# A change to a kernel

A Trainium2 kernel in raw Bass. Each change is traced through the code before it is run; then its result is given, and at the end why.

## The inputs

From the reference program:

~~~python
D_MODEL = 1024
BATCH = 1
SEQ = 256
DEPTH = 2
HEAD_DIM = 64
CONV_CH = D_MODEL // 4
FOX_HEADS = (D_MODEL // 4) // HEAD_DIM
DIL_HEADS = (D_MODEL // 2) // HEAD_DIM
FOX_W = FOX_HEADS * HEAD_DIM
DIL_W = DIL_HEADS * HEAD_DIM
CONV_K = 31
DIL_CONFIGS = ((128, 1), (512, 4), (2048, 16))
BLK = 128
ROPE_THETA = 10000.0
D_FF = 2816
ALPHA = (2 * DEPTH) ** 0.25
BETA = (8 * DEPTH) ** -0.25
LN_EPS = 1e-5
FORGET_BIAS_CENTER = 3.0
IN_WIDTHS = (CONV_CH, CONV_CH, FOX_W, FOX_W, FOX_W, FOX_HEADS, DIL_W, DIL_W, DIL_W)
IN_COLS = sum(IN_WIDTHS)
SPLIT_POINTS = tuple(int(v) for v in np.cumsum(IN_WIDTHS)[:-1])
kernel_name = "hymba_style_conv_fox_dilated_deepnorm"
_drawn_inputs = setup_inputs
def setup_inputs(seed: int = 0) -> dict:
    key = jax.random.key(seed)
    ks = jax.random.split(key, 12)
    f32 = jnp.float32
    x = jax.random.normal(ks[0], (BATCH, SEQ, D_MODEL), f32)
    w_in = jax.random.normal(ks[1], (DEPTH, D_MODEL, IN_COLS), f32) * D_MODEL ** -0.5
    w_o = jax.random.normal(ks[2], (DEPTH, D_MODEL, D_MODEL), f32) * (D_MODEL ** -0.5) * BETA
    forget_bias = FORGET_BIAS_CENTER + 0.5 * jax.random.normal(ks[3], (DEPTH, FOX_HEADS), f32)
    conv_w = jax.random.normal(ks[4], (DEPTH, CONV_K, CONV_CH), f32) * CONV_K ** -0.5
    conv_b = 0.02 * jax.random.normal(ks[5], (DEPTH, CONV_CH), f32)
    conv_ln_g = 1.0 + 0.02 * jax.random.normal(ks[6], (DEPTH, CONV_CH), f32)
    conv_ln_b = 0.02 * jax.random.normal(ks[7], (DEPTH, CONV_CH), f32)
    ffn_w_in = jax.random.normal(ks[8], (DEPTH, 2, D_MODEL, 2 * D_FF), f32) * D_MODEL ** -0.5
    ffn_w_out = jax.random.normal(ks[9], (DEPTH, 2, D_FF, D_MODEL), f32) * (D_FF ** -0.5) * BETA
    ln_g = 1.0 + 0.02 * jax.random.normal(ks[10], (DEPTH, 3, D_MODEL), f32)
    ln_b = 0.02 * jax.random.normal(ks[11], (DEPTH, 3, D_MODEL), f32)
    return {"x": x, "w_in": w_in, "w_o": w_o, "forget_bias": forget_bias,
            "conv_w": conv_w, "conv_b": conv_b, "conv_ln_g": conv_ln_g,
            "conv_ln_b": conv_ln_b, "ffn_w_in": ffn_w_in, "ffn_w_out": ffn_w_out,
            "ln_g": ln_g, "ln_b": ln_b}
def setup_inputs(seed=0):
    import zlib
    import numpy as np
    out = dict(_drawn_inputs(seed))
    spreads = {}
    factors = {'conv_b': 8.0, 'conv_ln_g': 22.221, 'conv_ln_b': 22.446, 'forget_bias': 26.488}
    for name, (base, spread) in spreads.items():
        noise = np.random.default_rng([zlib.crc32(name.encode()), seed]).standard_normal(out[name].shape)
        drawn = base * np.exp(spread * noise) if base else spread * noise
        out[name] = __import__('jax').numpy.asarray(drawn.astype(out[name].dtype))
    for name, factor in factors.items():
        out[name] = (out[name] * factor).astype(out[name].dtype)
    return out
~~~

## The kernel

This version passes the check below. Parts that the changes do not touch are left out, as marked.

~~~python
from contextlib import ExitStack
import numpy as np
import concourse.bass as bass
from concourse import mybir
F32 = mybir.dt.float32
F32R = mybir.dt.float32r
ALU = mybir.AluOpType
ACT = mybir.ActivationFunctionType
AX = mybir.AxisListType
P = 128
SEQ, D, DEPTH = 256, 1024, 2
T = SEQ // P
KT = D // P
BANK = 512
HALVES = D // BANK
HD = 64
CONV_CH, FOX_H, DIL_H, CONV_K = 256, 4, 8, 31
CB = CONV_CH // P
D_FF = 2816
CHUNK = 256
NCH = D_FF // CHUNK
ALPHA = (2 * DEPTH) ** 0.25
SCALE = (0.5, 1.0, 0.5)
EPS = 1e-5
MASKED = -(2.0 ** 100)
COL_CONV, COL_FQK, COL_FV = 0, 512, 1024
COL_CQ = COL_FV + FOX_H * HD + FOX_H
COL_CK, COL_CV = COL_CQ + DIL_H * HD, COL_CQ + 2 * DIL_H * HD
FVF = FOX_H * HD + FOX_H
FFN_UNITS = 3 * NCH
MIX_UNITS = 15
BASE = {0: 0, 1: FFN_UNITS, 2: FFN_UNITS + MIX_UNITS}
UNITS = 2 * FFN_UNITS + MIX_UNITS
RING = 3
# ... lines 35 to 71 stand in the diff
    inv = (1.0 / (np.float32(10000.0) ** (np.arange(0, HD, 2, dtype=np.float32) / np.float32(HD)))).astype(np.float32)
    ang = (pos[:, None] * inv[None, :]).astype(np.float32)
# ... lines 74 to 76 left out
    q, k = np.arange(SEQ)[:, None], np.arange(SEQ)[None, :]
    causal = k <= q
    count = (causal & (q - k <= 128)).astype(int) + (causal & ((q - k) % 4 == 0)) + (causal & ((q - k) % 16 == 0))
# ... lines 80 to 84 left out
    after = tri((q > k).astype(np.float32))
# ... lines 86 to 88 left out
def trunk(nc, x, w_in, w_o, ffn_in, ffn_out, ln_gb, conv_wb, rows, consts, out):
    with ExitStack() as ctx:
        def sb(name, shape, dt=F32):
            return ctx.enter_context(nc.sbuf_tensor(name, shape, dt))
        def sem(name):
            return ctx.enter_context(nc.semaphore(name))
        raw = sb("raw", [P, RING, SLOT])
# ... lines 96 to 100 left out
        yT_hi = sb("yT_hi", [P, KT, SEQ], F32R)
# ... lines 102 to 118 left out
        conv_u = sb("conv_u", [P, T, CONV_CH])
# ... lines 120 to 128 left out
        cv = sb("cv", [P, T, DIL_H * HD])
        fqT = sb("fqT", [P, FOX_H // 2, SEQ])
        fkT = sb("fkT", [P, FOX_H // 2, SEQ])
        fv = sb("fv", [P, T, FOX_H * HD])
        fz = sb("fz", [P, T, FOX_H])
        fe = sb("fe", [P, T, FOX_H])
        fl = sb("fl", [P, T, FOX_H])
        lf = sb("lf", [P, T, FOX_H])
        lg = sb("lg", [P, FOX_H, CAUSAL])
        prob = sb("prob", [P, 4, CAUSAL])
# ... lines 139 to 141 left out
        rden = sb("rden", [P, 2, T])
        bank = [ctx.enter_context(nc.psum_tensor(f"bank{i}", [P, BANK], F32)) for i in range(4)]
        ybank = [ctx.enter_context(nc.psum_tensor(f"ybank{i}", [P, BANK], F32)) for i in range(4)]
        at, view = 0, []
        for width in (P, P, P, CAUSAL, 2 * CAUSAL, T * 32, T * 64):
            view.append(cst[:, at:at + width])
            at += width
        ident, ones, tri_le, tri_after, masks, cos_t, sin_t = view
# ... lines 150 to 153 left out
        fbias = small[:, 2 * CONV_CH:2 * CONV_CH + FOX_H]
        per = {}
        def counted(name, n):
            s = sem(name)
            per[name] = n
            return s
# ... lines 160 to 162 left out
        unit_used = counted("unit_used", UNITS)
# ... lines 164 to 170 left out
        hT_psum = counted("hT_psum", 2)
        hT_hi_done = counted("hT_hi_done", 2 * NCH)
# ... lines 173 to 179 stand in the diff
        var_ready = counted("var_ready", 3 * T + T)
        rstd_ready = counted("rstd_ready", 3 * T + T)
# ... lines 182 to 187 left out
        proj_done = counted("proj_done", 6 * T)
        egate_ready = counted("egate_ready", T)
        u_ready = counted("u_ready", T)
        rope_mul = counted("rope_mul", 2 * T)
        rope_ready = counted("rope_ready", 2 * T)
        cv_ready = counted("cv_ready", T)
        fv_ready = counted("fv_ready", T)
        fz_ready = counted("fz_ready", T)
        lf_ready = counted("lf_ready", 1)
        fe_ready = counted("fe_ready", 1)
        fl_ready = counted("fl_ready", 2)
        lg_ready = counted("lg_ready", 1)
        uT_psum = counted("uT_psum", 1)
# ... lines 201 to 206 left out
        cln_ready = counted("cln_ready", T)
# ... lines 208 to 210 left out
        yaT_ready = counted("yaT_ready", 1)
        s_done = counted("s_done", HEADS)
# ... lines 213 to 220 stand in the diff
        y_hi_done = counted("y_hi_done", HEADS // 2)
        y_ready = counted("y_ready", HEADS // 2)
# ... lines 223 to 232 left out
        def count(s, l, k):
            return l * per[s.name] + k
# ... lines 235 to 240 left out
        def _(eng):
# ... lines 242 to 251 left out
            def load_ffn_in(l, w, u_static, u, half, c):
                wait_slot(l, u)
                s = u_static % RING
                for g in range(2):
                    dst = raw[:, s, 0:UNIT].rearrange("p (k g n) -> p k g n", k=4, g=2)[:, :, g, :]
                    src = ffn_in_v[bass.ds(2 * l + w, 1), g, :, 4 * half:4 * half + 4, bass.ds(c * CHUNK, CHUNK)]
                    eng.dma_start(dst, src.rearrange("a p k n -> (a p) k n")).then_inc(raw_loaded[s], 16)
            def load_ffn_out(l, w, u_static, u, c):
                wait_slot(l, u)
                s = u_static % RING
                for j in range(2):
                    dst = raw[:, s, 0:UNIT].rearrange("p (k n) -> p k n", k=2)[:, j, :]
                    src = ffn_out_v[bass.ds(2 * l + w, 1), :, bass.ds(2 * c + j, 1), :]
                    eng.dma_start(dst, src.rearrange("a p k n -> (a p) (k n)")).then_inc(raw_loaded[s], 16)
# ... lines 266 to 280 left out
            def load_unit(l, u, view, source):
                wait_slot(l, BASE[1] + u)
                k = source.shape[1] // 2
                for j in range(2):
                    eng.dma_start(view[:, j * k:j * k + k, :], source[:, j * k:j * k + k, :])\
                       .then_inc(raw_loaded[u % RING], 16)
            def mixer(l):
# ... lines 288 to 299 stand in the diff
                        eng.dma_start(small[:, :], rows[bass.ds(l, 1), 0, :].broadcast_to([P, rows.shape[2]]))\
                           .then_inc(small_loaded, 16)
                        eng.dma_start(cwb[:, :, :].rearrange("p c k -> p (c k)"),
                                      conv_wb[bass.ds(l, 1)].rearrange("a p n -> (a p) n")).then_inc(small_loaded, 16)
                for u, (k0, _) in WO_KT.items():
                    view = raw[:, u % RING, 0:UNIT].rearrange("p (k n) -> p k n", k=2)
# ... lines 306 to 310 left out
            def load_pieces(u):
                src = ffn_in[0, 0].rearrange("(k p) (g n) -> p k g n", p=P, g=2)
                for k in range(4):
                    dst = raw[:, u, k * BANK:(k + 1) * BANK].rearrange("p (g n) -> p g n", g=2)
                    eng.dma_start(dst, src[:, 4 * u + k, :, 0:CHUNK]).then_inc(piece_loaded[4 * u + k], 16)
# ... lines 316 to 328 left out
        def _(eng):
            def wait_unit(l, u):
                eng.wait_ge(lo_done, unit_count(l, u) + RING)
            def frees(first, signal):
                if signal is not None:
                    first.then_inc(signal, 1)
            def transposes(dst, blocks, last_unit=None):
                for n, blk in enumerate(blocks):
                    m = eng.transpose(dst[:, n * P:(n + 1) * P], blk, ident)
                    if n == 0:
                        frees(m, last_unit)
                return m
# ... lines 341 to 353 left out
            def project(dst, slot, half, t, width=BANK, kts=4, last_unit=None, parts=("hi", "lo"),
                        ks=None, onto=False):
                wh = w_hi[:, slot, 0:kts * width].rearrange("p (k n) -> p k n", k=kts)
                wl = w_lo[:, slot, 0:kts * width].rearrange("p (k n) -> p k n", k=kts)
                tok = slice(t * P, (t + 1) * P)
                for k in ks or range(kts):
                    kk = kts * half + k
                    if "hi" in parts:
                        m = eng.matmul(dst, xT_hi[:, kk, tok], wh[:, k, :], start=kk == 0 and not onto, stop=False,
                                       skip_group_check=onto)
                        if k == 0:
                            frees(m, last_unit)
                        m = eng.matmul(dst, xT_hi[:, kk, tok], wl[:, k, :], start=False, stop=False,
                                       skip_group_check=onto)
                    if "lo" in parts:
                        m = eng.matmul(dst, xT_lo[:, kk, tok], wh[:, k, :], start=False, stop=kk == KT - 1,
                                       skip_group_check=onto)
                return m
# ... lines 372 to 455 left out
            def ffn(l, w):
# ... lines 457 to 471 left out
                def gate_up(c, last_unit=None):
# ... lines 473 to 475 left out
                    if last_unit is not None:
                        gate_up_T(s[2], 0, 0, last_unit)
                        gate_up_T(s[2], 0, 1).then_inc(unit_used, 1)
                        hidden_T(l, w)
                    else:
                        gate_up_wide(s[2], 0, 0)
                        gate_up_wide(s[2], 0, 1).then_inc(unit_used, 1)
# ... lines 483 to 488 left out
                def chunk(c, last_unit=None):
# ... lines 490 to 493 left out
                    out_product(s[1], hT[0], 1).then_inc(unit_used, 1)
# ... lines 495 to 503 left out
                out_product(s[1], hT[0], 1, halves=(1,)).then_inc(unit_used, 1)
                out_product(s[2], hT[1], 1, ends=y_done)
# ... lines 506 to 516 stand in the diff
                        .then_inc(convT_psum, 1)
                    return
                fox = p >= DIL_H // 2
                n = p - fox * DIL_H // 2
                qs, ks = (fqT, fkT) if fox else (qT, kT)
# ... lines 522 to 531 left out
                for i in range(2 if fox else 0):
                    h = 2 * n + i
                    eng.wait_ge(lg_ready, count(lg_ready, l, 1))
                    eng.matmul(bank[i][:, 0:P], tri_le, lg[:, h, 0:P], start=False, stop=False, skip_group_check=True)
                    eng.matmul(bank[i][:, P:2 * P], ones, lg[:, h, 0:P], start=False, stop=False,
                               skip_group_check=True)
# ... lines 538 to 566 stand in the diff
                        m = eng.matmul(bank[3][i * HD:(i + 1) * HD, toks], v[:, t, (n + i) * HD:(n + i + 1) * HD],
                                       probT[:, i, cols], start=t == 0, stop=t == 1)
                m.then_inc(pv_done, 1)
            def project_T(slot, half, m, last_unit=None):
                wh = w_hi[:, slot, 0:UNIT].rearrange("p (k n) -> p k n", k=4)
                wl = w_lo[:, slot, 0:UNIT].rearrange("p (k n) -> p k n", k=4)
                dst, cols = ybank[m // 2][:, (m % 2) * SEQ:(m % 2 + 1) * SEQ], slice(m * P, (m + 1) * P)
                for k in range(4):
                    kk = 4 * half + k
                    e = eng.matmul(dst, wh[:, k, cols], xT_hi[:, kk, :], start=kk == 0 and m % 2 == 0, stop=False,
                                   skip_group_check=True)
                    if k == 0:
                        frees(e, last_unit)
                    eng.matmul(dst, wh[:, k, cols], xT_lo[:, kk, :], start=False, stop=False, skip_group_check=True)
                    e = eng.matmul(dst, wl[:, k, cols], xT_hi[:, kk, :], start=False, stop=kk == KT - 1,
                                   skip_group_check=True)
                return e
            def fill(l, u, t, half):
                s, part = u % RING, (u, t, half)
# ... lines 586 to 611 stand in the diff
                    yT = yT_hi[:, k0:k0 + 2, :], yT_lo[:, k0:k0 + 2, :]
                    m = out_product(s, yT, t, ends=y_done if u == 14 else None, halves=(half,),
                                    last_unit=unit_used if u == 11 and first else None)
                    if u < 14 and last:
                        m.then_inc(unit_used, 1)
            def rotated_T(l, which, last_unit):
                for n in which:
                    eng.wait_ge(rope_ready, count(rope_ready, l, n + 1))
                    if n == 1:
                        eng.wait_ge(uT_ready, count(uT_ready, l, 1))
                    if n >= 2:
                        eng.wait_ge(qkT_ready, count(qkT_ready, l, n - 1))
                    transposes(bank[3 - n % T], [qk[:, n % T, p * P:(p + 1) * P] for p in range(4)],
                               last_unit if n % T == 0 else None).then_inc(qk_psum, 1)
            def mixer(l):
                b = BASE[1]
                for t in range(T):
# ... lines 629 to 632 left out
                    if t == T - 1:
                        m.then_inc(unit_used, 1)
                    else:
# ... lines 636 to 668 stand in the diff
                        if lagged and i in (1, 2):
# ... lines 670 to 675 stand in the diff
            open_sums()
            eng.wait_ge(cst_loaded, 16)
# ... lines 678 to 680 left out
                ffn(l, 1)
        @block.scalar
# ... lines 683 to 689 stand in the diff
            def pieces_hi(u):
                for k in range(4):
                    cols = slice(k * BANK, (k + 1) * BANK)
                    eng.wait_ge(piece_loaded[4 * u + k], 16)
                    eng.activation(w_hi[:, u, cols], raw[:, u, cols], ACT.Copy)\
                       .then_inc(piece_hi if k < 3 else hi_done, 1)
            def stage_hi(l, j, tiles):
                for t in tiles:
                    for h in range(HALVES):
                        eng.wait_ge(xT_psum, count(xT_psum, l, 4 * j + 2 * t + h + 1))
                        eng.activation(xT_hi[:, 4 * h:4 * h + 4, t * P:(t + 1) * P],
                                       bank[2 + h][:, :].rearrange("p (k n) -> p k n", k=4), ACT.Copy)\
                           .then_inc(xT_hi_done, 1)
            def begin_sum(l, j, t):
# ... lines 704 to 711 stand in the diff
                    eng.wait_ge(xn_ready, count(xn_ready, l, 4 * j + 2 * t + h + 1))
                    eng.activation(ybank[2 * t + h][:, :], xn[:, t, h * BANK:(h + 1) * BANK], ACT.Copy,
                                   scale=ALPHA / SCALE[j]).then_inc(sum_begun, 1)
# ... lines 715 to 717 left out
            def halves_out(l, w, f, c, j):
                eng.wait_ge(gu_done, count(gu_done, l, f * T + j + 1 + c * T))
                eng.wait_ge(h_ready, count(h_ready, l, f * T + c * T))
                eng.activation(gate[:, j, :], bank[2 * j][:, 0:SEQ], ACT.Copy).then_inc(gate_copied, 1)
                eng.wait_ge(hT_ready, count(hT_ready, l, f + c))
                eng.activation(hid[:, j, :], bank[2 * j + 1][:, 0:SEQ], ACT.Copy).then_inc(up_copied, 1)
# ... lines 724 to 730 left out
            def hidden_hi(l, b, f, c, buf=0):
                eng.wait_ge(h_ready, count(h_ready, l, (f + 1) * T + c * T))
                if buf == 0:
                    eng.wait_ge(unit_used, unit_count(l, b + 3 * c + 1 + RING))
                eng.activation(hT[buf][0], hid[:, :, :], ACT.Copy).then_inc(hT_hi_done, 1)
            def ffn(l, w):
                b, f = BASE[2 * w], w * NCH
                first, last = l == w == 0, l == DEPTH - 1 and w == 1
# ... lines 739 to 776 left out
            def mixer(l):
                b = BASE[1]
                stage_hi(l, 1, (0,))
                split_hi(l, b, 2)
                stage_hi(l, 1, (1,))
                for t in range(T):
                    eng.wait_ge(proj_done, count(proj_done, l, t + 1))
# ... lines 784 to 807 stand in the diff
                def exponent(p, i):
                    h = 2 * p + i
                    eng.wait_ge(mx_ready, count(mx_ready, l, h + 1))
                    for t, cols in enumerate((slice(0, P), slice(P, CAUSAL))):
# ... lines 812 to 829 stand in the diff
                        if kind == "pair":
                            exponent(p, i)
                        if s == FQ_STEP:
# ... lines 833 to 848 stand in the diff
                    if s == CONV_SLOT + 1:
# ... lines 850 to 861 stand in the diff
            eng.dma_start(cst[:, 0:EARLY], consts[:, 0:EARLY]).then_inc(cst_loaded, 16)
# ... lines 863 to 868 left out
        @block.vector
# ... lines 870 to 876 stand in the diff
            def pieces_lo(u):
                for k in range(4):
                    cols = slice(k * BANK, (k + 1) * BANK)
# ... lines 880 to 894 left out
            def layer_norm(l, j, next_unit):
                def step(t, k):
                    return count(ln_step, l, 5 * (T * j + t) + k)
                for t in range(T):
                    for h in range(HALVES):
                        eng.wait_ge(y_done, count(y_done, l, HALVES * (T * j + t) + h + 1))
                        eng.bn_stats(stats[:, t, h, :], ybank[2 * t + h][:, :]).then_inc(ln_step, 1)
                    wait_apart(ln_step, step(t, 2), t)
                    eng.bn_aggr(mv[:, t, :], stats[:, t, :, :].rearrange("p a b -> p (a b)")).then_inc(ln_step, 1)
                    eng.wait_ge(ln_step, step(t, 3))
# ... lines 905 to 975 left out
            def gated_conv_input(l, t):
                eng.wait_ge(egate_ready, count(egate_ready, l, t + 1))
                eng.tensor_tensor(conv_u[:, t, :], bank[t][:, 0:CONV_CH], egate[:, t, :], ALU.mult)\
                   .then_inc(u_ready, 1)
            def rope(l, n):
                t, src = n % T, ybank[n]
                eng.wait_ge(proj_done, count(proj_done, l, T + n + 1))
                if n > 0:
                    eng.wait_ge(rope_ready, count(rope_ready, l, n))
                eng.tensor_tensor(rope_c[:, :].rearrange("p (g e) -> p g e", e=32),
                                  src[:, :].rearrange("p (g e) -> p g e", e=32),
                                  cos_t[:, t:t + 1, :].broadcast_to([P, 2 * DIL_H, 32]), ALU.mult)
                halves = dict(h=DIL_H, s=2)
                swapped = src[:, :].rearrange("p (h s e) -> p h s e", **halves)[:, :, ::-1, :]
                sin4 = sin_t[:, t, :].rearrange("p (h s e) -> p h s e", h=1, s=2).broadcast_to([P, DIL_H, 2, 32])
                eng.tensor_tensor(rope_s[:, :].rearrange("p (h s e) -> p h s e", **halves), swapped, sin4, ALU.mult)\
                   .then_inc(rope_mul, 1)
                if n >= T:
# ... lines 994 to 1001 stand in the diff
                        src, w = uT[:, cb, k:k + SEQ], cwb[:, cb, k:k + 1]
                        if k == 0:
                            eng.tensor_scalar(acc[:, cb, :], src, w, cwb[:, cb, CONV_K:CONV_K + 1], ALU.mult, ALU.add)\
                               .then_inc(conv_step, 1)
                        else:
                            eng.wait_ge(conv_step, count(conv_step, l, CB * (k - 1) + cb + 1))
                            eng.scalar_tensor_tensor(acc[:, cb, :], src, w, acc[:, cb, :], ALU.mult, ALU.add)\
                               .then_inc(conv_step, 1)
            def conv_norm_first(l):
                src = bank[0]
                eng.wait_ge(convT_psum, count(convT_psum, l, 1))
                for t in range(T):
                    eng.bn_stats(stats[:, t, 0, :], src[:, t * CONV_CH:(t + 1) * CONV_CH]).then_inc(cln_step, 1)
# ... lines 1015 to 1017 left out
                for t in range(T):
                    eng.wait_ge(cln_step, count(cln_step, l, T + t + 1))
                    eng.tensor_scalar(vareps[:, t:t + 1], mv[:, t, 1:2], EPS, None, ALU.add).then_inc(var_ready, 1)
                    eng.scalar_tensor_tensor(ya[:, t, :], src[:, t * CONV_CH:(t + 1) * CONV_CH], mv[:, t, 0:1], conv_g,
                                             ALU.subtract, ALU.mult).then_inc(cln_step, 1)
                for t in range(T):
                    eng.wait_ge(rstd_ready, count(rstd_ready, l, RSTD_CONV + t + 1))
# ... lines 1025 to 1039 stand in the diff
                    at = slice(CAUSAL * (h >= DIL_H) + cols.start, CAUSAL * (h >= DIL_H) + cols.stop)
                    e = eng.tensor_tensor_reduce(masked[:, h % 2, cols], bank[h % 2][:, cols], masks[:, at], 1.0,
                                                 3.0e38, ALU.add, ALU.min, negmax[:, h % 2, t:t + 1])
                e.then_inc(mx_ready, 1)
# ... lines 1044 to 1056 stand in the diff
                    eng.wait_ge(y_hi_done, count(y_hi_done, l, pair + 1))
                    eng.tensor_tensor(yT_lo[:, Y_KT[pair], :], bank[3][:, 0:SEQ], yT_hi[:, Y_KT[pair], :].bitcast(F32),
                                      ALU.subtract).then_inc(y_ready, 1)
            def mixer(l):
                b = BASE[1]
                eng.wait_ge(setup_done, 1)
                split_lo(l, b, 2)
# ... lines 1064 to 1117 stand in the diff
            eng.memset(uT[:, :, 0:CONV_K - 1], 0.0)
            for l in range(DEPTH):
# ... lines 1120 to 1165 left out
~~~

## The check

Each version is built for the chip and then run in the instruction-level simulator with its race detector on. The run must end, and the outputs must be finite and agree with the reference within bounds. A version can fail by a data race, a semaphore race, a deadlock, NaN or inf, wrong values, a read of memory that it has not written, or a refusal by the build. The simulator fills memory that was never written with NaN and refuses most reads of bytes that still belong to an earlier tile. The race detector takes semaphore waits and drains, with what follows from them, as order. Queue order serves between TensorE's matmuls and transposes, except in the row-tile case below; on another engine it does not order a compute instruction's write after an earlier compute instruction's read, whatever the distance. It also counts as data races, when nothing orders them, two engines on one PSUM bank and 32-partition quadrant, reads included; two matmuls from different row tiles of one tiling mode into one bank and quadrant; and two Pool instructions in which different Q7 cores both read or both write the same 16 partitions, the cores being counted from each operand's start partition. A wait on an engine's compute instruction covers its earlier compute instructions. Most reads of SBUF or PSUM bytes last written under another tensor's name are refused, padding included.

## Change 1, to the kernel above

~~~diff
--- before.py
+++ after.py
@@ -35,37 +35,37 @@
 UNIT = 4 * BANK
 SLOT = KT * FVF
 assert UNITS % RING == 0 and all(b % RING == 0 for b in BASE.values()) and SLOT >= UNIT
-SLOTS = [("pair", 0), ("pair", 1), ("pair", 2), ("pair", 3), ("pair", 4), ("conv", 0), ("pair", 5)]
+SLOTS = [("pair", 0), ("pair", 1), ("pair", 2), ("pair", 3), ("pair", 4), ("pair", 5), ("conv", 0)]
 CONV_SLOT = SLOTS.index(("conv", 0))
 STEPS = len(SLOTS) + 1
 HEADS = DIL_H + FOX_H
 PAIRS = HEADS // 2
-FILL = {0: ([(8, 0, 0), (8, 0, 1), (8, 1, 0), (8, 1, 1)], [], [], []),
-        1: ([(9, 0, 0)], [(9, 0, 1)], [(9, 1, 0)], []),
-        2: ([(9, 1, 1)], [(10, 0, 0)], [(10, 0, 1)], []),
-        3: ([(10, 1, 0)], [(10, 1, 1)], [(11, 1, 0)], []),
-        4: ([(11, 1, 1)], [(11, 0, 0)], [(11, 0, 1)], []),
+FILL = {0: ([(9, 0, 0), (9, 0, 1), (9, 1, 0)], [], [], []),
+        1: ([(9, 1, 1)], [], [(10, 0, 0)], []),
+        2: ([(10, 0, 1)], [(10, 1, 0)], [(10, 1, 1)], []),
+        3: ([], [(11, 1, 0)], [(11, 1, 1)], []),
+        4: ([(11, 0, 0)], [(11, 0, 1)], [], []),
         5: ([(12, 0, 0)], [(12, 0, 1)], [(12, 1, 0)], []),
-        6: ([(12, 1, 1)], [(13, 0, 0)], [(13, 0, 1)], []),
-        7: ([], [(13, 1, 0)], [], [(13, 1, 1), (14, 0, 0), (14, 0, 1), (14, 1, 0), (14, 1, 1)])}
+        6: ([], [], [], [(12, 1, 1)]),
+        7: ([(13, 0, 0), (13, 0, 1)], [(13, 1, 0), (13, 1, 1), (14, 0, 0), (14, 0, 1), (14, 1, 0), (14, 1, 1)], [], [])}
 ORDER = [part for step in range(STEPS) for group in FILL[step] for part in group]
-FIRST = {u: next(p for p in ORDER if p[0] == u) for u in range(8, 15)}
-LAST = {u: [p for p in ORDER if p[0] == u][-1] for u in range(8, 15)}
-HI_AT = {0: 10, 1: 11, 3: 12, 4: 13, 5: 14, 6: 15}
-FV_STEP, FL_STEP, LG_STEP, FQ_STEP = 1, 2, 3, 3
-BEGIN_AT = {2: 1, 4: 0}
-WO_KT = {11: (4, 5), 12: (6, 7), 13: (0, 1), 14: (2, 3)}
+FIRST = {u: next(p for p in ORDER if p[0] == u) for u in range(9, 15)}
+LAST = {u: [p for p in ORDER if p[0] == u][-1] for u in range(9, 15)}
+HI_AT = {0: 11, 2: 12, 4: 13, 5: 14, 6: 15}
+FQ_STEP = 3
+BEGIN_AT = {1: 1, 3: 0}
+WO_KT = {11: (4, 5), 12: (6, 7), 13: (2, 3), 14: (0, 1)}
 Y_KT = (4, 5, 6, 7, 2, 3)
 RSTD_AT, RSTD_CONV = (0, 4, 6), 2
 EARLY = P
 CAUSAL = 3 * P
 TAPS_AT = {}
 _tap = 1
-for _where, _n in [(("unit", 5), 5), (("unit", 6), 6), (("unit", 7), 7)] + \
-        [(("step", s), n) for s, n in enumerate((4, 1, 1, 2, 4))]:
+for _where, _n in [(("unit", 4), 3), (("unit", 6), 3), (("unit", 8), 5), (("unit", 9), 3)] + \
+        [(("step", s), n) for s, n in enumerate((3, 1, 4, 1, 4, 3))]:
     TAPS_AT[_where] = range(_tap, _tap + _n)
     _tap += _n
-assert len(ORDER) == 28 and len(TAPS_AT) == 8
+assert len(ORDER) == 24
 assert sum(len(r) for r in TAPS_AT.values()) == CONV_K - 1
 def consts_array():
     pos = np.arange(SEQ, dtype=np.float32)
@@ -173,7 +173,6 @@
         hT_ready = counted("hT_ready", 2 * NCH)
         sum_open = sem("sum_open")
         zeros_ready = sem("zeros_ready")
-        fv_zeroed = counted("fv_zeroed", T)
         sum_begun = counted("sum_begun", 3 * T * HALVES)
         y_done = counted("y_done", 3 * T * HALVES)
         ln_step = counted("ln_step", 3 * T * 5)
@@ -213,8 +212,7 @@
         mx_ready = counted("mx_ready", HEADS)
         exp_done = counted("exp_done", HEADS)
         rden_done = counted("rden_done", HEADS)
-        p_even = counted("p_even", PAIRS)
-        p_odd = counted("p_odd", PAIRS)
+        p_ready = counted("p_ready", HEADS)
         pT_psum = counted("pT_psum", HEADS)
         pT_ready = counted("pT_ready", HEADS)
         pv_done = counted("pv_done", PAIRS)
@@ -288,12 +286,12 @@
                 w_l = w_in_v[bass.ds(l, 1)].rearrange("a p k n -> (a p) k n")
                 o_l = w_o_v[bass.ds(l, 1)].rearrange("a p k n -> (a p) k n")
                 for g, col in enumerate((COL_CONV, COL_CQ, COL_CK, COL_CV, COL_FQK)):
-                    if col == COL_FQK:
+                    if col == COL_CV:
                         load_gb(l, 1)
-                        view = raw[:, 8 % RING, :].rearrange("p (k n) -> p k n", k=KT)
-                        load_unit(l, 8, view, w_l[:, :, COL_FV:COL_FV + FVF])
+                        view = raw[:, 6 % RING, :].rearrange("p (k n) -> p k n", k=KT)
+                        load_unit(l, 6, view, w_l[:, :, COL_FV:COL_FV + FVF])
                     for half in range(2):
-                        u = 2 * g + half + (col == COL_FQK)
+                        u = 2 * g + half + (g >= 3)
                         view = raw[:, u % RING, 0:UNIT].rearrange("p (k n) -> p k n", k=4)
                         load_unit(l, u, view, w_l[:, 4 * half:4 * half + 4, col:col + BANK])
                     if g == 0:
@@ -506,11 +504,10 @@
             def scores(l, s):
                 kind, p = SLOTS[s]
                 if s == 0:
-                    eng.wait_ge(cv_ready, count(cv_ready, l, T))
+                    eng.wait_ge(fv_ready, count(fv_ready, l, T))
+                    eng.wait_ge(fz_ready, count(fz_ready, l, T))
                 elif SLOTS[s - 1][0] == "pair":
                     eng.wait_ge(mx_ready, count(mx_ready, l, 2 * SLOTS[s - 1][1] + 2))
-                else:
-                    eng.wait_ge(cln_ready, count(cln_ready, l, T))
                 if kind == "conv":
                     eng.wait_ge(conv_step, count(conv_step, l, CB * CONV_K))
                     transposes(bank[0], [acc[:, cb, t * P:(t + 1) * P] for t in range(T) for cb in range(CB)])\
@@ -538,29 +535,24 @@
                     eng.matmul(bank[i][:, P:CAUSAL], tri_le, lg[:, h, P:CAUSAL], start=False, stop=True,
                                skip_group_check=True).then_inc(s_done, 1)
             def conv_y_T(l):
-                eng.wait_ge(pT_ready, count(pT_ready, l, 2 * PAIRS - 2))
+                eng.wait_ge(pT_ready, count(pT_ready, l, 2 * PAIRS))
                 eng.wait_ge(ya_ready, count(ya_ready, l, 1))
                 transposes(bank[2], [yb[:, t, cb * P:(cb + 1) * P] for cb in range(CB) for t in range(T)])\
                     .then_inc(yaT_psum, 1)
             def probs_T(l, p, i):
                 h = 2 * p + i
-                if i == 0:
-                    eng.wait_ge(p_even, count(p_even, l, p + 1))
-                else:
-                    eng.wait_ge(p_odd, count(p_odd, l, p + 1))
+                eng.wait_ge(p_ready, count(p_ready, l, h + 1))
                 if h > 0:
                     eng.wait_ge(pT_ready, count(pT_ready, l, h))
-                if p == PAIRS - 1:
-                    eng.wait_ge(yaT_ready, count(yaT_ready, l, 1))
                 transposes(bank[2], [prob[:, h % 4, j * P:(j + 1) * P] for j in range(3)]).then_inc(pT_psum, 1)
             def values(l, p):
                 eng.wait_ge(pT_ready, count(pT_ready, l, 2 * p + 2))
                 if p > 0:
                     eng.wait_ge(y_ready, count(y_ready, l, p))
                 if p >= DIL_H // 2:
-                    eng.wait_ge(fv_ready, count(fv_ready, l, T))
                     v, n = fv, 2 * p - DIL_H
                 else:
+                    eng.wait_ge(cv_ready, count(cv_ready, l, T))
                     v, n = cv, 2 * p
                 for t, (cols, toks) in enumerate(((slice(0, SEQ), slice(0, SEQ)), (slice(SEQ, CAUSAL), slice(P, SEQ)))):
                     for i in range(2):
@@ -586,26 +578,18 @@
                 first, last = part == FIRST[u], part == LAST[u]
                 if first:
                     wait_unit(l, BASE[1] + u)
-                if u == 8:
-                    if first:
-                        eng.wait_ge(fv_zeroed, count(fv_zeroed, l, T))
-                    m = project(ybank[2 + t][:, 0:FVF], s, 0, t, FVF, KT, ks=range(4 * half, 4 * half + 4), onto=True)
-                    if half == 1:
-                        m.then_inc(proj_done, 1)
-                elif u in (9, 10):
-                    if u == 9 and first:
-                        eng.wait_ge(rope_mul, count(rope_mul, l, T))
-                    m = project_T(s, u - 9, 2 * t + half, unit_used if u == 9 and first else None)
+                if u in (9, 10):
+                    m = project_T(s, u - 9, 2 * t + half)
                     if u == 10 and half == 1:
                         m.then_inc(proj_done, 1)
                     elif last:
                         m.then_inc(unit_used, 1)
                 else:
                     if first:
-                        if u == 13:
+                        if u == 14:
                             eng.wait_ge(yaT_ready, count(yaT_ready, l, 1))
                         else:
-                            eng.wait_ge(y_ready, count(y_ready, l, {11: 2, 12: 4, 14: 6}[u]))
+                            eng.wait_ge(y_ready, count(y_ready, l, {11: 2, 12: 4, 13: 6}[u]))
                     if u == 11 and half == 0:
                         eng.wait_ge(sum_begun, count(sum_begun, l, 4 + (2 if t == T - 1 else 4)))
                     k0 = WO_KT[u][0]
@@ -636,33 +620,34 @@
                         wait_unit(l, b + 1)
                     eng.wait_ge(xT_ready, count(xT_ready, l, 4 + 2 * t + 2))
                     project(bank[t][:, :], 1, 1, t).then_inc(proj_done, 1)
-                for g, dst in enumerate((ybank[0:2], ybank[2:4], bank[0:2]), 1):
-                    if g == 3:
-                        eng.wait_ge(u_ready, count(u_ready, l, T))
+                def halves(u, dst, last_unit=None, between=None):
                     for half in range(2):
-                        u = 2 * g + half
-                        wait_unit(l, b + u)
+                        wait_unit(l, b + u + half)
                         for t in range(T):
-                            m = project(dst[t][:, :], u % RING, half, t,
-                                        last_unit=unit_used if g == 1 and half == t == 0 else None)
+                            m = project(dst[t][:, :], (u + half) % RING, half, t,
+                                        last_unit=last_unit if half == t == 0 else None)
                             if half == 1:
                                 m.then_inc(proj_done, 1)
                         if half == 0:
                             m.then_inc(unit_used, 1)
-                        if g == 3 and half == 0:
-                            rotated_T(l, range(2, 4), None)
-                    if g == 1:
-                        eng.wait_ge(u_ready, count(u_ready, l, T))
-                        transposes(bank[2], [conv_u[:, t, cb * P:(cb + 1) * P] for cb in range(CB) for t in range(T)],
-                                   unit_used).then_inc(uT_psum, 1)
-                    elif g == 2:
-                        rotated_T(l, range(2), unit_used)
+                            if between is not None:
+                                between()
+                def conv_input_T():
+                    eng.wait_ge(u_ready, count(u_ready, l, T))
+                    transposes(bank[2], [conv_u[:, t, cb * P:(cb + 1) * P] for cb in range(CB) for t in range(T)])\
+                        .then_inc(uT_psum, 1)
+                halves(2, ybank[0:2], unit_used, conv_input_T)
+                halves(4, ybank[2:4], unit_used)
+                rotated_T(l, range(2), unit_used)
+                wait_unit(l, b + 6)
+                for t in range(T):
+                    project(bank[t][:, 0:FVF], 6 % RING, 0, t, FVF, KT).then_inc(proj_done, 1)
+                eng.wait_ge(rope_mul, count(rope_mul, l, 2 * T))
+                halves(7, ybank[2:4], unit_used, lambda: rotated_T(l, range(2, 4), None))
                 eng.wait_ge(setup_done, 1)
                 for s in range(STEPS):
                     if s < len(SLOTS):
                         scores(l, s)
-                    if s == CONV_SLOT + 1:
-                        conv_y_T(l)
                     groups = FILL[s]
                     lagged = s > 0 and SLOTS[s - 1][0] == "pair"
                     for i in range(4):
@@ -670,6 +655,8 @@
                             probs_T(l, SLOTS[s - 1][1], i - 1)
                         if lagged and i == 3:
                             values(l, SLOTS[s - 1][1])
+                        if s == CONV_SLOT + 1 and i == 1:
+                            conv_y_T(l)
                         for part in groups[i]:
                             fill(l, *part)
             eng.sem_inc(unit_used, RING - 1)
@@ -683,7 +670,7 @@
         def _(eng):
             def split_hi(l, b, u, c=0):
                 s = (b + u) % RING
-                width = SLOT if b == BASE[1] and u == 8 and isinstance(c, int) else UNIT
+                width = SLOT if b == BASE[1] and u == 6 and isinstance(c, int) else UNIT
                 eng.wait_ge(raw_loaded[s], slot_load(l, b + u, c))
                 eng.wait_ge(unit_used, unit_count(l, b + u + 3 * c))
                 eng.activation(w_hi[:, s, 0:width], raw[:, s, 0:width], ACT.Copy).then_inc(hi_done, 1)
@@ -704,8 +691,7 @@
                 if j == 1 and t == 0:
                     eng.wait_ge(qkT_ready, count(qkT_ready, l, 2 * T + 2))
                 elif j == 1:
-                    eng.wait_ge(fv_ready, count(fv_ready, l, T))
-                    eng.wait_ge(fz_ready, count(fz_ready, l, T))
+                    eng.wait_ge(cv_ready, count(cv_ready, l, T))
                 elif l == j == 0:
                     eng.wait_ge(sum_open, 1)
                 for h in range(HALVES):
@@ -784,24 +770,40 @@
                     eng.activation(egate[:, t, :], bank[t][:, CONV_CH:2 * CONV_CH], ACT.Sigmoid)\
                        .then_inc(egate_ready, 1)
                     split_hi(l, b, 3 + t)
-                split_hi(l, b, 5)
                 eng.wait_ge(uT_psum, count(uT_psum, l, 1))
                 eng.activation(uT[:, :, CONV_K - 1:], bank[2][:, :].rearrange("p (c n) -> p c n", c=CB), ACT.Copy)\
                    .then_inc(uT_ready, 1)
+                split_hi(l, b, 5)
                 split_hi(l, b, 6)
                 split_hi(l, b, 7)
-                for n in range(2 * T):
+                def rotated_out(n):
                     t = n % T
-                    if n == T:
-                        split_hi(l, b, 8)
                     eng.wait_ge(qk_psum, count(qk_psum, l, n + 1))
                     dst = (qT, kT)[n // T]
                     eng.activation(dst[:, :, t * P:(t + 1) * P], bank[3 - t][:, :].rearrange("p (k n) -> p k n", k=4),
                                    ACT.Copy, scale=-HD ** -0.5 if n < T else 1.0).then_inc(qkT_ready, 1)
+                rotated_out(0)
+                rotated_out(1)
+                split_hi(l, b, 8)
+                for t in range(T):
+                    eng.wait_ge(proj_done, count(proj_done, l, 3 * T + t + 1))
+                    eng.activation(fv[:, t, :], bank[t][:, 0:FOX_H * HD], ACT.Copy).then_inc(fv_ready, 1)
                 split_hi(l, b, 9)
-                for t in range(T):
-                    eng.wait_ge(proj_done, count(proj_done, l, 3 * T + t + 1))
-                    eng.activation(cv[:, t, :], bank[t][:, :], ACT.Copy).then_inc(cv_ready, 1)
+                eng.wait_ge(fe_ready, count(fe_ready, l, 1))
+                eng.activation(fl[:, :, :], fe[:, :, :], ACT.Exp).then_inc(fl_ready, 1)
+                eng.wait_ge(fl_ready, count(fl_ready, l, 1))
+                eng.activation(fl[:, :, :], fl[:, :, :], ACT.Ln, bias=1.0).then_inc(fl_ready, 1)
+                rotated_out(2)
+                rotated_out(3)
+                split_hi(l, b, 10)
+                eng.wait_ge(lf_ready, count(lf_ready, l, 1))
+                for h in range(FOX_H):
+                    for t, cols in enumerate((slice(0, P), slice(P, CAUSAL))):
+                        e = eng.activation(lg[:, h, cols], tri_after[:, cols], ACT.Copy, scale=lf[:, t, h:h + 1])
+                e.then_inc(lg_ready, 1)
+                for t in range(T):
+                    eng.wait_ge(proj_done, count(proj_done, l, 4 * T + t + 1))
+                    eng.activation(cv[:, t, :], ybank[2 + t][:, :], ACT.Copy).then_inc(cv_ready, 1)
                 def probs_out(p, i):
                     eng.wait_ge(pT_psum, count(pT_psum, l, 2 * p + i + 1))
                     eng.activation(probT[:, i, :], bank[2][:, 0:CAUSAL], ACT.Copy).then_inc(pT_ready, 1)
@@ -812,18 +814,9 @@
                         e = eng.activation(prob[:, h % 4, cols], masked[:, i, cols], ACT.Exp, scale=-1.0,
                                            bias=negmax[:, i, t:t + 1], accum_out=den[:, i, t:t + 1])
                     e.then_inc(exp_done, 1)
-                def normalise_even(p):
-                    h = 2 * p
-                    eng.wait_ge(rden_done, count(rden_done, l, h + 1))
-                    for t, cols in enumerate((slice(0, P), slice(P, CAUSAL))):
-                        e = eng.activation(prob[:, h % 4, cols], prob[:, h % 4, cols], ACT.Copy,
-                                           scale=rden[:, 0, t:t + 1])
-                    e.then_inc(p_even, 1)
                 for s in range(STEPS):
                     kind, p = SLOTS[s] if s < len(SLOTS) else ("none", 0)
                     lagged = s > 0 and SLOTS[s - 1][0] == "pair"
-                    if s in BEGIN_AT and BEGIN_AT[s] == 0:
-                        begin_sum(l, 1, 0)
                     for i in range(2):
                         if lagged:
                             probs_out(SLOTS[s - 1][1], i)
@@ -833,16 +826,12 @@
                             eng.wait_ge(proj_done, count(proj_done, l, 5 * T + i + 1))
                             eng.activation((fqT, fkT)[i][:, :, :], ybank[i][:, :].rearrange("p (k n) -> p k n", k=2),
                                            ACT.Copy, scale=(-HD ** -0.5, 1.0)[i]).then_inc(qkT_ready, 1)
-                        if s == FV_STEP:
-                            eng.wait_ge(proj_done, count(proj_done, l, 4 * T + i + 1))
-                            eng.activation(fv[:, i, :], ybank[2 + i][:, 0:FOX_H * HD], ACT.Copy).then_inc(fv_ready, 1)
-                    if s == FL_STEP:
-                        eng.wait_ge(fe_ready, count(fe_ready, l, 1))
-                        eng.activation(fl[:, :, :], fe[:, :, :], ACT.Exp).then_inc(fl_ready, 1)
-                        eng.wait_ge(fl_ready, count(fl_ready, l, 1))
-                        eng.activation(fl[:, :, :], fl[:, :, :], ACT.Ln, bias=1.0).then_inc(fl_ready, 1)
-                    if kind == "pair":
-                        normalise_even(p)
+                    if s in BEGIN_AT:
+                        begin_sum(l, 1, BEGIN_AT[s])
+                    if lagged:
+                        pair = SLOTS[s - 1][1]
+                        eng.wait_ge(pv_done, count(pv_done, l, pair + 1))
+                        eng.activation(yT_hi[:, Y_KT[pair], :], bank[3][:, 0:SEQ], ACT.Copy).then_inc(y_hi_done, 1)
                     if s == CONV_SLOT:
                         eng.wait_ge(cln_ready, count(cln_ready, l, T))
                         eng.activation(yb[:, :, :], ya[:, :, :], ACT.Silu).then_inc(ya_ready, 1)
@@ -850,12 +839,6 @@
                         eng.wait_ge(yaT_psum, count(yaT_psum, l, 1))
                         eng.activation(yT_hi[:, 0:CB, :], bank[2][:, :].rearrange("p (k n) -> p k n", k=CB), ACT.Copy)\
                            .then_inc(yaT_hi_done, 1)
-                    if s in BEGIN_AT and BEGIN_AT[s] == 1:
-                        begin_sum(l, 1, 1)
-                    if lagged:
-                        pair = SLOTS[s - 1][1]
-                        eng.wait_ge(pv_done, count(pv_done, l, pair + 1))
-                        eng.activation(yT_hi[:, Y_KT[pair], :], bank[3][:, 0:SEQ], ACT.Copy).then_inc(y_hi_done, 1)
                     if s in HI_AT:
                         split_hi(l, b, HI_AT[s])
                 split_hi(l, b, 16)
@@ -870,7 +853,7 @@
         def _(eng):
             def split_lo(l, b, u, c=0):
                 s = (b + u) % RING
-                width = SLOT if b == BASE[1] and u == 8 and isinstance(c, int) else UNIT
+                width = SLOT if b == BASE[1] and u == 6 and isinstance(c, int) else UNIT
                 eng.wait_ge(hi_done, count(hi_done, l, b + u + 1 + 3 * c))
                 eng.tensor_tensor(w_lo[:, s, 0:width], raw[:, s, 0:width], w_hi[:, s, 0:width].bitcast(F32),
                                   ALU.subtract).then_inc(lo_done, 1)
@@ -994,8 +977,6 @@
                     eng.wait_ge(qk_psum, count(qk_psum, l, n - T + 1))
                 eng.wait_ge(rope_mul, count(rope_mul, l, n + 1))
                 eng.tensor_tensor(qk[:, n % T, :], rope_c[:, :], rope_s[:, :], ALU.add).then_inc(rope_ready, 1)
-                if n >= T:
-                    eng.memset(src[:, 0:FVF], 0.0).then_inc(fv_zeroed, 1)
             def taps(l, which):
                 for k in which:
                     for cb in range(CB):
@@ -1025,15 +1006,17 @@
                     eng.wait_ge(cln_step, count(cln_step, l, 2 * T + t + 1))
                     eng.scalar_tensor_tensor(ya[:, t, :], ya[:, t, :], rstd[:, t:t + 1], conv_b, ALU.mult, ALU.add)\
                        .then_inc(cln_ready, 1)
+            def gate_sums(l):
+                for t in range(T):
+                    eng.wait_ge(fv_ready, count(fv_ready, l, t + 1))
+                    eng.tensor_tensor(fz[:, t, :], bank[t][:, FOX_H * HD:FVF], fbias, ALU.add).then_inc(fz_ready, 1)
+                eng.wait_ge(fz_ready, count(fz_ready, l, T))
+                eng.scalar_tensor_tensor(fe[:, :, :], fz[:, :, :], -1.0, fz[:, :, :], ALU.mult, ALU.min)\
+                   .then_inc(fe_ready, 1)
             def log_gates(l):
                 eng.wait_ge(fl_ready, count(fl_ready, l, 2))
                 eng.scalar_tensor_tensor(lf[:, :, :], fz[:, :, :], 0.0, fl[:, :, :], ALU.min, ALU.subtract)\
                    .then_inc(lf_ready, 1)
-                eng.wait_ge(lf_ready, count(lf_ready, l, 1))
-                for h in range(FOX_H):
-                    for t, cols in enumerate((slice(0, P), slice(P, CAUSAL))):
-                        e = eng.tensor_scalar(lg[:, h, cols], tri_after[:, cols], lf[:, t, h:h + 1], None, ALU.mult)
-                e.then_inc(lg_ready, 1)
             def mask_and_max(l, h):
                 eng.wait_ge(s_done, count(s_done, l, h + 1))
                 for t, cols in enumerate((slice(0, P), slice(P, CAUSAL))):
@@ -1044,13 +1027,12 @@
             def inverse(l, h):
                 eng.wait_ge(exp_done, count(exp_done, l, h + 1))
                 eng.reciprocal(rden[:, h % 2, :], den[:, h % 2, :]).then_inc(rden_done, 1)
-            def normalise_odd(l, p):
-                h = 2 * p + 1
+            def normalise(l, h):
                 eng.wait_ge(rden_done, count(rden_done, l, h + 1))
                 for t, cols in enumerate((slice(0, P), slice(P, CAUSAL))):
-                    e = eng.tensor_scalar(prob[:, h % 4, cols], prob[:, h % 4, cols], rden[:, 1, t:t + 1], None,
+                    e = eng.tensor_scalar(prob[:, h % 4, cols], prob[:, h % 4, cols], rden[:, h % 2, t:t + 1], None,
                                           ALU.mult)
-                e.then_inc(p_odd, 1)
+                e.then_inc(p_ready, 1)
             def y_split_lo(l, s):
                 if s >= 2 and SLOTS[s - 2][0] == "pair":
                     pair = SLOTS[s - 2][1]
@@ -1064,54 +1046,49 @@
                 for t in range(T):
                     gated_conv_input(l, t)
                     split_lo(l, b, 3 + t)
-                split_lo(l, b, 5)
-                rope(l, 0)
-                rope(l, 1)
-                split_lo(l, b, 6)
                 eng.wait_ge(small_loaded, count(small_loaded, l, 32))
                 eng.wait_ge(uT_ready, count(uT_ready, l, 1))
                 taps(l, range(1))
-                taps(l, TAPS_AT["unit", 5])
+                taps(l, TAPS_AT["unit", 4])
+                split_lo(l, b, 5)
+                rope(l, 0)
+                split_lo(l, b, 6)
+                rope(l, 1)
+                taps(l, TAPS_AT["unit", 6])
                 split_lo(l, b, 7)
                 rope(l, 2)
-                taps(l, TAPS_AT["unit", 6][:2])
                 rope(l, 3)
-                taps(l, TAPS_AT["unit", 6][2:])
                 split_lo(l, b, 8)
-                taps(l, TAPS_AT["unit", 7])
+                gate_sums(l)
+                taps(l, TAPS_AT["unit", 8])
                 split_lo(l, b, 9)
+                log_gates(l)
+                taps(l, TAPS_AT["unit", 9])
+                split_lo(l, b, 10)
                 for s in range(STEPS):
                     kind, p = SLOTS[s] if s < len(SLOTS) else ("none", 0)
+                    y_split_lo(l, s)
                     if kind == "pair":
                         mask_and_max(l, 2 * p)
                         mask_and_max(l, 2 * p + 1)
-                    y_split_lo(l, s)
                     if s == CONV_SLOT:
                         conv_norm_first(l)
-                    if s - 1 in HI_AT:
+                    if s - 1 in HI_AT and s < CONV_SLOT:
                         split_lo(l, b, HI_AT[s - 1])
                     step_taps = TAPS_AT.get(("step", s), ())
                     if kind == "pair":
                         inverse(l, 2 * p)
+                        normalise(l, 2 * p)
                         taps(l, step_taps[:1])
                         inverse(l, 2 * p + 1)
-                        normalise_odd(l, p)
+                        normalise(l, 2 * p + 1)
                         taps(l, step_taps[1:])
-                    if s == FV_STEP:
-                        for t in range(T):
-                            eng.wait_ge(fv_ready, count(fv_ready, l, t + 1))
-                            eng.tensor_tensor(fz[:, t, :], ybank[2 + t][:, FOX_H * HD:FVF], fbias, ALU.add)\
-                               .then_inc(fz_ready, 1)
-                        eng.wait_ge(fz_ready, count(fz_ready, l, T))
-                        eng.scalar_tensor_tensor(fe[:, :, :], fz[:, :, :], -1.0, fz[:, :, :], ALU.mult, ALU.min)\
-                           .then_inc(fe_ready, 1)
-                    if s == LG_STEP:
-                        log_gates(l)
                     if s == CONV_SLOT + 1:
+                        split_lo(l, b, 14)
                         eng.wait_ge(yaT_hi_done, count(yaT_hi_done, l, 1))
                         eng.tensor_tensor(yT_lo[:, 0:CB, :], bank[2][:, :].rearrange("p (k n) -> p k n", k=CB),
                                           yT_hi[:, 0:CB, :].bitcast(F32), ALU.subtract).then_inc(yaT_ready, 1)
-                y_split_lo(l, STEPS)
+                        split_lo(l, b, 15)
                 layer_norm(l, 1, BASE[2] + 1)
             eng.sem_inc(lo_done, RING)
             eng.memset(hid[:, :, :], 0.0).then_inc(zeros_ready, 1)
~~~

### Trace

**Step 1, inventory.**
- Constants: SLOTS puts conv last (CONV_SLOT 6). Unit 8 leaves FILL; HI_AT, BEGIN_AT, WO_KT and TAPS_AT change.
- Semaphores: fv_zeroed, p_even and p_odd go; p_ready (12) comes.
- Loads: the 2080-wide forget/value unit becomes unit 6 in slot 0, cv becomes units 7 and 8, and load_gb(l,1) moves earlier.
- TensorE: fv goes to bank[0:2], cv to ybank[2:4]. Waits change in scores, probs_T, values and fill. conv_y_T moves to step 7, i == 1.
- ScalarE: new evacuation order, lg built here, normalise_even gone, begin_sum moved.
- VectorE: memset gone, gate_sums before the steps, all normalising here, new split order.

**Step 2, counts and shapes.** The taps are 3+3+5+3 = 14 before the steps and 3+1+4+1+4+3 = 16 in steps 0..5, together 30 = CONV_K-1. All six tap steps are pairs, so none is skipped. ORDER has 3+2+3+2+2+3+1+8 = 24 parts.
proj_done: conv 1-2, q 3-4, k 5-6, fv 7-8, cv 9-10, fqk 11-12. ScalarE waits 3T+t+1 = 7,8 for fv, 4T+t+1 = 9,10 for cv and 5T+i+1 = 11,12 for fqk; all match. Unit 6 loads eight k-tiles of 260, and both splits use width SLOT at u == 6.

**Step 3, is every unit freed once?** The first matmul of halves(2) frees unit 1, and its half 0 frees unit 2. halves(4) frees 3 and 4, rotated_T(range(2)) frees 5, halves(7) frees 6 and then 7. Unit 9's first part no longer frees a predecessor, its last part frees 9, and 11's first part frees 10. The old code had to free unit 7 between its projection and the first fill; that place is in the left-out scores lines, and it now serves unit 8. The chain keeps its length. Those lines are not printed.

**Step 4, can the front part lock?** ScalarE split_hi 4 needs unit 1 used, given by halves(2) once unit 2 is split. conv_input_T waits `u_ready` 2; VectorE gives it after split_lo 3, which needs only unit 0. uT evacuation then precedes split_hi 5, and taps wait uT_ready before split_lo 5. TensorE reaches unit 5 only after issuing uT, so no cycle.
Rope 2 waits qk_psum 1, from rotated_T(0), which needs rope_ready 1. TensorE waits rope_mul 4 after fv; ropes 2 and 3 need qk_psum 1,2 and hi 7, which needs unit 4 used. All precede that wait.
ScalarE waits fe_ready after split_hi 9. The latter needs unit 6 used, from halves(7). fe needs fv_ready and lo 8; hi 8 needs unit 5 used. log_gates follows split_lo 9, whose hi is already issued. The lf wait comes after split_hi 10, which needs unit 7 used. The order closes.

**Step 5, PSUM in the front part.** fv overwrites bank[0:2]: the egate and product readers are covered by u_ready 2. gate_sums reads bank[t] only after `fv_ready` t+1, so ScalarE and VectorE do not meet in one bank. Scores wait fv_ready and fz_ready T before writing there. cv overwrites ybank[2:4] after rope_mul 4, the last VectorE reads. project_T into ybank[0:2] is behind the same wait. Bank[2] goes uT, then q rotated n=1 behind uT_ready, then k rotated n=3 behind qkT_ready 2.

**Step 6, are accumulator bits right under begin_sum?** In ybank[2:4] the cv projection writes all 512 columns, leaving the bits set. In ybank[0:2], m=0 starts and m=1 fills the other 256 columns, likewise for m=2,3. The Trainium skill's PSUM page says an engine write leaves the bits alone and a matmul without first_mm then adds where they are set. Unit 11 starts with t=1, waiting 4+2 = 6, then t=0 with 8, matching that sequence.

**Step 7, lg on ScalarE.** Is tri_after loaded for this new reader? VectorE waits `setup_done` at mixer start and used tri_after on that basis; ScalarE waits `lf_ready`, raised afterwards by VectorE, so the order carries over. Copy with a [P,1] scale is legal. At layer 1, lf is rewritten after fl_ready 4, later than ScalarE's layer-0 reads. fz is rewritten after fv_ready, itself after ScalarE saw lf_ready.

**Step 8, softmax steps.** Step 0: maxima 0,1, exponents, inverse, normalise, p_ready 1,2. Step 1 TensorE: probs_T waits p_ready 1 and 2, values waits pT_ready 2 and cv_ready. Step 3: values(2) waits y_ready 2, from y_split_lo(3), fed by ScalarE step 2. Step 6: pair 5 likewise, values(5) awaiting y_ready 5.
Could rden be overwritten under its reader? inverse waits exp_done, whose ScalarE instruction waited mx_ready from after the earlier normalise; ordered. prob slots repeat after two pairs, and ScalarE has by then waited pT_psum. probT is rewritten after pv_done.

**Step 9, later units.** Unit 11: hi at step 0 (8 used), lo at step 1, first use in step 3. Unit 12: hi at step 2 (9 used in step 1), lo at 3, used in 5 with y_ready 4. Unit 13: hi at 4 (10 freed in step 3), lo at 5, used in 7 with y_ready 6. Unit 14: hi at 5, lo at 7. Unit 15: hi at 6 after unit 12's last part, lo at 7. WO_KT 13 is (2,3), pairs 4 and 5; 14 is (0,1), the convolution.

**Step 10, conv at the end.** Step 6 transposes acc into bank[0] after mx_ready 12 and conv_step 62. Step 7, i == 1 writes bank[2] after pT_ready 12 and ya_ready. ScalarE copies, VectorE subtracts after yaT_hi_done, and unit 14 waits yaT_ready. VectorE's preceding split_lo 14 needs only hi 14 from step 5. The removed cln_ready wait guarded a following score write to bank[0]; none follows before LayerNorm. y_split_lo(7) handles pair 5; the dropped call at 8 would find conv.

**Step 11, earlier gb load.** load_gb's own waits are left out. It now follows unit 5's load, whose slot requires unit 2's lo, and VectorE makes that after the first LayerNorm, so VectorE's reads of the old rows precede it.

**Step 12, weighing.** No printed line gives a fault. The riskiest new access is ScalarE reading tri_after and lf for lg, closed by `eng.wait_ge(lf_ready, count(lf_ready, l, 1))`. Residual doubt lies in the left-out score lines and load_gb. The forecast is that this version will pass.

Verdict before the run: it passes the check (chance of passing: 86 in 100).

### Result

The version passed the check. It also gave the right result on a Trainium2 chip.

## Why change 1 passed

A near version failed with a data race:

~~~text
PsumBankConflict: PSUM bank conflict (core 0): DVE READ(bank0) and the earlier Activation READ(bank0) both use PSUM bank 0, partitions 0-31, and nothing orders them: the earlier instruction is Activation instruction #137 and engine DVE is only synchronized with Activation instructions through #136.
Prior Instruction I-3871 : ACT Activation wait:S[proj_done]>=7 out=[dt.float32@fv_set:[[512, 128], [1, 256]]] in=[dt.float32@bank0_set:[[512, 128], [1, 256]], 0, 1, 0] func=ActivationFunctionType.Copy  update:S[fv_ready]++1
[cut]
~~~

From that version to this one:

~~~diff
--- before.py
+++ after.py
@@ -1009,5 +1009,5 @@
             def gate_sums(l):
                 for t in range(T):
-                    eng.wait_ge(proj_done, count(proj_done, l, 3 * T + t + 1))
+                    eng.wait_ge(fv_ready, count(fv_ready, l, t + 1))
                     eng.tensor_tensor(fz[:, t, :], bank[t][:, FOX_H * HD:FVF], fbias, ALU.add).then_inc(fz_ready, 1)
                 eng.wait_ge(fz_ready, count(fz_ready, l, T))
~~~

The easiest place to break is the forget/value projection, which two engines now drain from bank[0:2]. For each t, ScalarE copies `bank[t][:, 0:FOX_H * HD]` into fv, and VectorE adds fbias to `bank[t][:, FOX_H * HD:FVF]`. The columns are disjoint and both accesses are reads, yet they share a bank and its quadrants. The PSUM page of the Trainium skill counts reads against reads as a collision, and the check states the same rule.

The line that keeps it right is `eng.wait_ge(fv_ready, count(fv_ready, l, t + 1))` in gate_sums: the copy itself raises fv_ready, so VectorE starts after it has completed. The near version waited there for `proj_done` at 3T+t+1, the same event ScalarE waits for. Nothing then ordered VectorE's read after ScalarE's copy. The message names exactly this: DVE READ(bank0) against Activation I-3871, which waits `proj_done` >= 7 and updates `fv_ready`, with VectorE synchronised only through Activation instruction #136 and the copy being #137.

The kernel before the change read ybank[2 + t] behind the same fv_ready wait. The next writer, scores at s == 0, waits for fv_ready and fz_ready at T, so both readers are done before bank[0:2] is rewritten.

The trace in hindsight. The forecast was right. Step 5 decided it: it notes that gate_sums reads bank[t] only after `fv_ready` t+1, "so ScalarE and VectorE do not meet in one bank". The near version's failure confirms that this wait carries the order. Step 3 rested on the left-out lines of scores for the release of unit 8. Step 11 rested on the left-out wait_slot and load_gb. The pass settles both for the simulated run.

To carry over. When a projection moves to a PSUM bank that two engines drain, check that the second reader waits for the first reader's own completion, not for the matmul both depend on, even if both only read and their columns are disjoint.
